# A change to a kernel

A Trainium2 kernel in raw Bass. Each change is traced through the code before it is run; then its result is given, and at the end why.

## The inputs

From the reference program:

~~~python
D_MODEL = 1024
BATCH = 1
SEQ = 256
DEPTH = 2
CHUNK = 64
Q_BLOCK = 128
MLA_HEADS = 8
MLA_NOPE = 64
MLA_ROPE = 32
MLA_V = 64
Q_LORA = 384
KV_LORA = 256
ROPE_THETA = 10000.0
SB_HEADS = 8
SB_DIM = 64
C_HEADS = 16
C_DIM = 64
LEFT_CHUNKS = 8
BAND = (LEFT_CHUNKS + 1) * CHUNK
REL_CLIP = 256
D_FF = -(-8 * D_MODEL // (3 * 256)) * 256
EVEN_IN = Q_LORA + KV_LORA + MLA_ROPE + 3 * SB_HEADS * SB_DIM
MIX_EVEN = MLA_HEADS * MLA_V + SB_HEADS * SB_DIM
MIX_ODD = C_HEADS * C_DIM
N_EVEN = (DEPTH + 1) // 2
N_ODD = DEPTH // 2
RMS_EPS = 1e-6
DEPTH_2 = 1
N_META = 16
D_CONV = D_MODEL
CONV_WIDTH = 31
N_HEADS = 8
HEAD_DIM = 128
N_KV_HEADS = 2
N_IDX_HEADS = 8
IDX_DIM = 64
TOPK_MAX = 256
D_FF_2 = 2816
FFN_CONV_WIDTH = 3
EPS = 1e-6
META_BONUS = 1e30
COLS = (
    2 * D_CONV,
    N_HEADS * HEAD_DIM,
    N_KV_HEADS * HEAD_DIM,
    N_KV_HEADS * HEAD_DIM,
    N_IDX_HEADS * IDX_DIM,
    IDX_DIM,
    N_IDX_HEADS,
    2 * D_MODEL,
)
D_IN_PROJ = sum(COLS)
def setup_inputs(seed=0):
    out = dict(first_inputs(seed))
    for name, value in second_inputs(seed + 1).items():
        if name != "x":
            out[name + "_2"] = value
    return out
def setup_inputs(seed=0):
    import zlib
    import numpy as np
    out = dict(_drawn_inputs(seed))
    spreads = {}
    factors = {'ev_g_cq': 5.797,
     'ev_g_ckv': 4.306,
     'od_rel_bias': 9.857,
     'conv_ln_g_2': 2.795,
     'conv_ln_b_2': 8.0,
     'conv_dw_b_2': 8.0,
     'ffn_dw_b_2': 8.0}
    for name, (base, spread) in spreads.items():
        noise = np.random.default_rng([zlib.crc32(name.encode()), seed]).standard_normal(out[name].shape)
        drawn = base * np.exp(spread * noise) if base else spread * noise
        out[name] = __import__('jax').numpy.asarray(drawn.astype(out[name].dtype))
    for name, factor in factors.items():
        out[name] = (out[name] * factor).astype(out[name].dtype)
    return out
~~~

## The kernel

This version passes the check below. Parts that the changes do not touch are left out, as marked.

~~~python
from contextlib import ExitStack
import numpy as np
import concourse.bass as bass
from concourse import mybir
F32 = mybir.dt.float32
F32R = mybir.dt.float32r
BF16 = mybir.dt.bfloat16
ACT = mybir.ActivationFunctionType
ALU = mybir.AluOpType
AX = mybir.AxisListType.X
P = 128
SEQ, D, META = 256, 1024, 16
T1, T2 = SEQ, SEQ + META
KT = D // P
DFF = 2816
FT = DFF // P
UC = 256
# ... lines 18 to 20 left out
MLA_H, NOPE, ROPE_D, VD = 8, 64, 32, 64
QL, KVL = 384, 256
SB_H, C_H, HD = 8, 16, 64
DH, KVH, IH, ID = 128, 2, 8, 64
# ... lines 25 to 28 left out
DOWN_WIDTHS = [n * UC for _ in range(D // UC) for _, n in DOWN_KT]
CK_W = 3 * P
# ... lines 31 to 36 left out
GAINS = {}
# ... lines 38 to 41 left out
def shape_constants():
# ... lines 43 to 56 left out
    parts = {
        "ident": np.eye(P), "ones": np.ones((P, T2)),
        "chunk_mask": np.where(k // CHUNK <= q // CHUNK, 0.0, NEG),
# ... lines 60 to 65 left out
    where, at = {}, 0
    for name, a in parts.items():
        where[name] = (at, a.shape[1])
        at += a.shape[1]
    return np.concatenate([a.astype(np.float32) for a in parts.values()], axis=1), where
def wait(eng, sem, value):
    if isinstance(value, int) and value <= 0:
        return
    eng.wait_ge(sem, value)
class Phase:
    def __init__(self, plan, units, body, group=1, dmas=None, peel=0, pairs=4, widths=None, first=0):
# ... lines 77 to 84 left out
        for n, d in enumerate(self.dmas):
# ... lines 86 to 111 left out
def build(nc, x, ev_w_in, ev_g_cq, ev_w_uq, ev_g_ckv, ev_w_ukv, ev_w_out, od_w_qkv, od_rel_bias,
# ... lines 113 to 118 left out
    def sem(name):
        if name not in sems:
            sems[name] = ctx.enter_context(nc.semaphore(name))
        return sems[name]
    def sb(name, shape, dt=F32, scope=None):
        return (scope or ctx).enter_context(nc.sbuf_tensor(name, shape, dt))
# ... lines 125 to 134 left out
    ffn_dw = sb("ffn_dw", [P, 2, 2 * FT * 2])
# ... lines 136 to 140 left out
    def c(name):
        at, n = where[name]
        return const[:, at:at + n]
# ... lines 144 to 146 left out
    with ExitStack() as s:
# ... lines 148 to 152 left out
        dw_rows = sb("dw_rows", [2 * 2 * FT, 2, P], scope=s)
# ... lines 154 to 176 left out
    with ExitStack() as s:
        a_hi = sb("a_hi", [P, FT, T1], F32R, scope=s)
        a_lo = sb("a_lo", [P, FT, T1], F32R, scope=s)
# ... lines 180 to 186 left out
    with ExitStack() as s:
        p3 = sb("p3", [P, 2, CK_W], scope=s)
        pt3 = sb("pt3", [P, 2, CK_W], scope=s)
        stat3 = sb("stat3", [P, 4, 4, 2], scope=s)
        with ExitStack() as t:
            qk_c = sb("qk_c", [P, 16, T1], scope=t)
        o3_hi = sb("o3_hi", [P, KT, T1], F32R, scope=s)
        o3_lo = sb("o3_lo", [P, KT, T1], F32R, scope=s)
        q_c, k_c = qk_c[:, 0:8, :], qk_c[:, 8:16, :]
        v_odd = sb("v_odd", [P, 2, KT, P], scope=s)
        q_pad_c = sb("q_pad_c", [P, 4, T1], scope=s)
        biased = sb("biased", [P, 2, CK_W], scope=s)
        bias_h = sb("bias_h", [P, C_H, 2 * P], scope=s)
    with ExitStack() as s:
        with ExitStack() as t:
            p4 = sb("p4", [P, 2, META + (META + P) + T2], scope=t)
        with ExitStack() as t:
# ... lines 204 to 243 left out
    ph_down0 = Phase(plan, 16, 8, group=4, widths=DOWN_WIDTHS)
# ... lines 245 to 260 left out
    for ph in plan["phases"]:
        widths += ph.widths
        for n, d in enumerate(ph.dmas):
# ... lines 264 to 268 left out
    def pairs_read(eng, ph):
        for n in range(4):
            wait(eng, pair_read[n], ph.used_after[n])
    def split_unit(ph, i, k):
        t = ph.u0 + (i * ph.body if isinstance(i, int) else 0) + k + AHEAD
        if isinstance(i, int):
# ... lines 275 to 277 left out
    def split_hi(ph, i, k):
        if (u := split_unit(ph, i, k)) is None:
            return
        turn, t, n = u
        nc.scalar.wait_ge(raw_landed[t % RAW], turn * (16 * ph.body // RAW) + landed[t])
        wait(nc.scalar, unit_done, turn * ph.body + (t - (RING - 1)))
        nc.scalar.activation(w_hi[t % RING][:, 0:n], raw[t % RAW][:, 0:n], ACT.Copy).then_inc(hi_done, 1)
    def split_lo(ph, i, k):
        if (u := split_unit(ph, i, k)) is None:
            return
        turn, t, n = u
        nc.vector.wait_ge(hi_done, turn * ph.body + (t + 1))
        nc.vector.tensor_tensor(w_lo[t % RING][:, 0:n], raw[t % RAW][:, 0:n], w_hi[t % RING][:, 0:n].bitcast(F32),
                                ALU.subtract).then_inc(lo_done, 1)
    prologue = Phase({"units": -AHEAD, "loads": [0] * RAW, "used": [0] * 4, "phases": []}, AHEAD, AHEAD)
    norm_at, norm_n = {}, [0, 0, 0]
    for name, nk, nsq in (("mix0", KT, 0), ("cq", 3, 3), ("ckv", 2, 2), ("ffn0", KT, KT), ("mix1", KT, KT),
# ... lines 295 to 297 left out
        norm_n[1] += 0 if name in ("ffn0", "mix1", "ffn1") else nk
# ... lines 299 to 303 left out
        for kt in range(nk):
            square(src(kt), kt, n)
        norm_finish_act(name, nk, cols, dim, split)
    def norm_finish_act(name, nk, cols, dim, split=None):
        one, at, _ = norm_at[name]
# ... lines 309 to 315 left out
        if split is not None:
            norm_round_act(at, nk, n, split[0])
    def norm_round_act(at, nk, n, hi):
        for kt in range(nk):
            nc.scalar.wait_ge(sem("un_done"), at + kt + 1)
            nc.scalar.activation(hi(kt), work[:, kt, 0:n], ACT.Copy).then_inc(sem("xh_done"), 1)
    def norm_pe(name, nk, n):
        at = norm_at[name][2]
        for kt in range(nk):
            nc.tensor.wait_ge(sem("sq_done"), at + kt + 1)
# ... lines 326 to 328 left out
    LATE = {"ffn0": ("ffn", 0), "mix1": ("mix", KT), "ffn1": ("ffn", KT)}
    folded, count = {}, 0
    for name in ("ffn0", "mix1", "ffn1", "final", "ffn2", "final2"):
        folded[name] = count
        count += 3 if name in LATE else 2
    def fold_squares(name, n):
        for j in (1, 2, 3) if name in LATE else (1, 2):
            nc.gpsimd.wait_ge(sem("sq_done"), norm_at[name][2] + 2 * j + 2)
            wait(nc.gpsimd, sem("sq_folded"), folded[name] + j - 1)
            first = paired(work)[:, 0, :, 0:n]
            nc.gpsimd.tensor_tensor(first, first, paired(work)[:, j, :, 0:n], ALU.add).then_inc(sem("sq_folded"), 1)
# ... lines 340 to 361 left out
    for name, nk in (("mix0", KT), ("cq", 3), ("ckv", 2), ("o0", KT), ("ffn0", KT), ("mix1", KT),
# ... lines 363 to 366 left out
    def norm_dve(name, src, gain, nk, n, split=None, into=None, roots=None):
# ... lines 368 to 374 left out
        for kt in range(nk):
            dst = work[:, kt, 0:n] if into is None else into(kt)
            nc.vector.scalar_tensor_tensor(out=dst, in0=src(kt), scalar=gains[:, g0 + kt:g0 + kt + 1],
                                           in1=rstd[:, 0:n] if roots is None else roots, op0=ALU.mult,
# ... lines 379 to 399 left out
        hi, lo = pw(w_hi[s], nk, n), pw(w_lo[s], nk, n)
# ... lines 401 to 403 left out
        hi, lo = pw(w_hi[s], nk, n), pw(w_lo[s], nk, n)
# ... lines 405 to 418 left out
    def two_tiles(ph, i, k, n, xh, xl, ready=None):
# ... lines 420 to 433 left out
    def down_unit(name, ph, i, k):
        s, p = begin_unit(ph, i, k)
        k0, nk = DOWN_KT[k % 4]
        if k < 4:
            nc.tensor.wait_ge(sem("ffn_lo"), 2 + FFN[name] + (k0 + nk + 1) // 2)
# ... lines 439 to 445 left out
    class Attention:
# ... lines 447 to 489 left out
        def P(self, e, b, key=None):
            _, nq, keys = self.blocks[b]
            at = self.cols[b] + (0 if key is None else sum(n for _, n in keys[:key]))
            n = sum(n for _, n in keys) if key is None else keys[key][1]
            return self.p[0:nq, e % 2, at:at + n]
        def pt_ps(self, e, b, key):
            _, nq, keys = self.blocks[b]
            bank, at = self.tcols[b][key]
            return ps[0:keys[key][1], self.pt_banks[e % len(self.pt_banks)][bank], at:at + nq]
        def PT(self, e, b, key):
            _, nq, keys = self.blocks[b]
            bank, at = self.tcols[b][key]
            return self.pt[0:keys[key][1], e % 2, 512 * bank + at:512 * bank + at + nq]
        def O(self, e, b):
            return ps[0:self.blocks[b][1], self.o_banks[e % 2], b * self.dv:(b + 1) * self.dv]
        def transposes(self, n, e):
            nc.tensor.wait_ge(sem("at_p"), n + (self.base + 1))
            wait(nc.tensor, sem("at_ptc"), n + (self.base + 1 - len(self.pt_banks)))
            for b, (_, nq, keys) in enumerate(self.blocks):
# ... lines 509 to 511 left out
        def values(self, n, e, v):
            nc.tensor.wait_ge(sem("at_ptc"), n + (self.base + 1))
            wait(nc.tensor, sem("at_oev"), n + (self.base - 1))
            for b, (_, nq, keys) in enumerate(self.blocks):
# ... lines 516 to 534 left out
        def exps(self, n, e, scale, src):
# ... lines 536 to 541 left out
            for b, (_, nq, _) in enumerate(self.blocks):
# ... lines 543 to 553 left out
        def outputs(self, n, e):
            nc.scalar.wait_ge(sem("at_o"), n + (self.base + 1))
            nc.scalar.wait_ge(sem("at_rsum"), n + (self.soft + 1))
            for b, (_, nq, _) in enumerate(self.blocks):
# ... lines 558 to 578 left out
        def maxima(self, n, e, scale, src):
            wait(nc.vector, sem("at_p"), n + (self.base - 3))
            for b, (_, nq, _) in enumerate(self.blocks):
# ... lines 582 to 585 left out
            nc.vector.tensor_scalar(self.stat[:, e, 1, 0:nb], self.stat[:, e, 0, 0:nb], -scale,
                                    None, ALU.mult).then_inc(sem("at_neg"), 1)
        def normalise(self, n, e):
# ... lines 589 to 598 left out
            for b, (_, nq, _) in enumerate(self.blocks):
                a = nc.vector.tensor_scalar(self.o(n, b), self.O(e, b), self.stat[0:nq, e, 3, b:b + 1],
                                            None, ALU.mult)
            a.then_inc(sem("at_oev"), 1)
        def dve(self, scale, src, before=None, between=None):
# ... lines 604 to 638 left out
    def masked_scores(att, e, b, terms, mask):
        out_ap = att.S(e, b)
        for t, (lhs, rhs) in enumerate(terms):
            nc.tensor.matmul(out_ap, lhs, rhs, start=t == 0, stop=False)
        _, nq, keys = att.blocks[b]
        own = sum(n for _, n in keys[:-1])
        return nc.tensor.matmul(out_ap[:, own:own + nq], ident_b[0:nq, 0:nq], mask[0:nq, 0:nq],
                                start=False, stop=True)
    def mla_scores(att, i, e, n):
        nc.tensor.wait_ge(sem("pad_done"), n + (att.base + 1))
        for b, (q0, nq, keys) in enumerate(att.blocks):
# ... lines 650 to 654 left out
    def pair_scores(q, kk, mask):
        def scores(att, i, e, n):
            nc.tensor.wait_ge(sem("pad_done"), n + (att.base + 1))
            for b, (q0, nq, keys) in enumerate(att.blocks):
# ... lines 659 to 663 left out
        vv = v.rearrange("p b (n d) -> p b n d", d=d)
        return lambda n, e, b, key: vv[:, key, n, :]
    GROUPS = 2 * KT
# ... lines 667 to 676 stand in the diff
    def half_bank(p):
        return ps[:, p, :].rearrange("p (t n) -> p t n", t=2)
    def qkv_banks(k):
# ... lines 680 to 685 left out
    CK_SPANS = ((0, P), (P, CK_W))
    def rope_pe(rot, tiles, n, first, banks):
        for t, x_ap in enumerate(tiles):
# ... lines 689 to 691 left out
    def rope_dve(tiles, cos, sin, n, first, tmp, banks):
        def add(t):
            nc.vector.wait_ge(sem("rope_sin"), first + t + 1)
            nc.vector.tensor_tensor(tiles[t], rot(t), tmp[:, (first + t) % 2, 0:n], ALU.add).then_inc(sem("rope_done"), 1)
        def rot(t):
            return ps[:, banks[(first + t) % len(banks)], 0:n]
        for t, x_ap in enumerate(tiles):
            nc.vector.wait_ge(sem("rot_done"), first + t + 1)
            wait(nc.vector, sem("rope_done"), first + t - 1)
            nc.vector.tensor_tensor(tmp[:, (first + t) % 2, 0:n], x_ap, cos, ALU.mult)
            nc.vector.tensor_tensor(rot(t), rot(t), sin, ALU.mult).then_inc(sem("rope_sin"), 1)
            if t:
                add(t - 1)
        add(len(tiles) - 1)
# ... lines 706 to 715 left out
    def turn_pe(o, blocks, n):
        for js, bank in turn_groups(n):
            for at, j in enumerate(js):
                for b, (q0, nq, _) in enumerate(blocks):
                    mm = nc.tensor.transpose(bank[:, at * n + q0:at * n + q0 + nq], o(b, j),
                                             ident[0:nq, 0:nq])
            mm.then_inc(sem("turned"), len(js))
    def turn_act(first, n, hi, skip=0):
# ... lines 724 to 727 left out
    def turn_dve(name, n, hi, lo, skip=0):
# ... lines 729 to 735 left out
    def residual_dve(ph, cols, group=1, late=None, roots=None):
        n = cols.stop - cols.start
        for i, k in ph.steps(nc.vector):
            split_lo(ph, i, k)
            if k % group == group - 1:
# ... lines 741 to 743 left out
                if roots is not None:
                    for t in range(2):
                        out_ap = ps[:, 2 * p + t, 0:n]
                        nc.vector.tensor_tensor(out_ap, out_ap, roots, ALU.mult).then_inc(sem("down_scaled"), 1)
                for t in range(2):
# ... lines 749 to 751 left out
                    nc.vector.tensor_tensor(hv, hv, ps[:, 2 * p + t, 0:n], ALU.add)\
                        .then_inc(pair_read[p] if t else sem("half_added"), 1)
                if late is not None:
                    for t in range(2):
                        late_lo(late, j, t)
# ... lines 757 to 761 left out
    def late_lo(name, j, t):
# ... lines 763 to 765 left out
        nc.vector.scalar_tensor_tensor(out=paired(u_lo)[:, j, t, 0:T1], in0=paired(h)[:, j, t, C1], scalar=gain,
                                       in1=paired(u_hi)[:, j, t, 0:T1].bitcast(F32), op0=ALU.mult, op1=ALU.subtract)\
            .then_inc(sem("xl_done"), 1)
    def scaled(out_ap, src):
        return nc.vector.tensor_tensor(out_ap, src, rstd[:, 0:T1].unsqueeze(1).to_broadcast([P, 2, T1]), ALU.mult)
    def splits_act(ph):
        for i, k in ph.steps(nc.scalar):
            split_hi(ph, i, k)
    def residual_act(ph, cols, group=1, late=None):
        n = cols.stop - cols.start
        before = 4 * [ph_out0, ph_down0, ph_out1, ph_down1, ph_merge, ph_down2].index(ph)
# ... lines 777 to 784 left out
        def late_part(i, k, j):
            for t in range(2):
                added(i, k, j, t)
                late_hi(late, j, t)
            for t in range(2):
                squares(j, t)
        one_behind = late is not None and group == 1
        for i, k in ph.steps(nc.scalar):
            split_hi(ph, i, k)
# ... lines 794 to 796 left out
            elif k % group == group - 1:
                j = i * ph.groups + k // group
                if late is not None:
# ... lines 800 to 807 left out
        for i, k in ph.steps(nc.tensor):
            two_tiles(ph, i, k, n, xh, xl, split if k == 0 else None)
    FFN = {"ffn0": 0, "ffn1": FT // 2, "ffn2": FT}
    DOWNS = [ph_down0, ph_down1]
    def ffn_act(name, ph):
        for i, k in ph.steps(nc.scalar):
            split_hi(ph, i, k)
            j, s, p = i * 2 + k // 2, (k // 2) % 2, ph.pair(k)
            if isinstance(i, int) and i == k == 0:
                late_roots(name)
                nc.scalar.preload_act_table_set("silu_and_others")
            if k % 2 == 0:
                nc.scalar.wait_ge(pair_read[p], ph.used_before(i, k) + 1)
                nc.scalar.activation(act_g[:, s], act_g[:, s], ACT.Silu).then_inc(sem("silu_done"), 1)
            else:
                nc.scalar.wait_ge(pair_read[p], ph.used_before(i, k) + 1)
                nc.scalar.activation(paired(a_hi)[:, j], act_a[:, s], ACT.Copy).then_inc(sem("ffn_hi"), 1)
    def ffn_lo(name, j, s):
        nc.vector.wait_ge(sem("ffn_hi"), j + (FFN[name] + 1))
        nc.vector.tensor_tensor(paired(a_lo)[:, j], act_a[:, s], paired(a_hi)[:, j].bitcast(F32), ALU.subtract)\
            .then_inc(sem("ffn_lo"), 1)
    def ffn_dve(name, ph):
        for i, k in ph.steps(nc.vector):
            split_lo(ph, i, k)
            j, s, p = i * 2 + k // 2, (k // 2) % 2, ph.pair(k)
            nc.vector.wait_ge(unit_done, ph.unit(i, k) + 1)
            if k % 2 == 0:
                if isinstance(i, int) and i == k == 0:
                    nc.vector.wait_ge(sem("rstd_done"), norm_at[name][0] + 1)
                scaled(act_g[:, s], pair_ap(p, T1)).then_inc(pair_read[p], 1)
                continue
            nc.vector.wait_ge(sem("silu_done"), j + (FFN[name] + 1))
            nc.vector.wait_ge(sem("ffn_lo"), j + (FFN[name] + 1))
            nc.vector.tensor_tensor(act_a[:, s], pair_ap(p, T1), act_g[:, s], ALU.mult)\
                .then_inc(pair_read[p], 1)
            ffn_lo(name, j, s)
    def ffn_pe(ph, n, name):
        for i, k in ph.steps(nc.tensor):
            late = name in LATE and isinstance(i, int) and i == 0
# ... lines 847 to 853 stand in the diff
        for i, k in ph.steps(nc.tensor):
            down_unit(name, ph, i, k)
    def column_units(w, per):
        def unit(i, k):
            if isinstance(i, int):
# ... lines 859 to 870 left out
    def load(ph, i, k, src, nk=KT, n=UC):
# ... lines 872 to 887 left out
    def _(sp):
        def load_rows():
            rows = sem("rows_landed")
            for name, src in (("mix", g_mix), ("ffn", g_ffn), ("final", g_final.unsqueeze(0)), ("cq", ev_g_cq),
                              ("ckv", ev_g_ckv), ("mix2", mix_norm_g_2), ("ln_g", conv_ln_g_2),
                              ("ln_b", conv_ln_b_2), ("dw_b", conv_dw_b_2), ("ffn2", ffn_norm_g_2),
                              ("final2", final_norm_g_2.unsqueeze(0))):
                at, n = GAINS[name]
                nc.sync.dma_start(gain_rows[at:at + n, :], src.rearrange("a (r p) -> (a r) p", p=P)).then_inc(rows, 16)
            taps = ffn_dw_w_2[0]
            nc.sync.dma_start(dw_rows[:, 0, :], taps[0:2].rearrange("w (t p) -> (w t) p", p=P)).then_inc(rows, 16)
            nc.sync.dma_start(dw_rows[0:2 * FT, 1, :], taps[2].rearrange("(t p) -> t p", p=P)).then_inc(rows, 16)
            nc.sync.dma_start(dw_rows[2 * FT:, 1, :], ffn_dw_b_2[0].rearrange("(t p) -> t p", p=P)).then_inc(rows, 16)
# ... lines 901 to 907 left out
        for k in range(9):
# ... lines 909 to 912 left out
            elif k == 2:
# ... lines 914 to 916 left out
                for r in range(4):
                    at = P + r * ROPE_D
                    nc.sync.dma_start(v[:, :, at:at + ROPE_D], u[:, :, rope_col:b_col]).then_inc(landed_sem, 16)
# ... lines 920 to 941 left out
        load_down(ph_down0, w_down[0])
# ... lines 943 to 951 left out
        v, u, at = pw(slot, KT, 2 * ID + IH), w.rearrange("(k p) n -> p k n", p=P), 2 * D + 8 * UC
        for r in range(2):
            nc.sync.dma_start(v[:, :, r * ID:(r + 1) * ID], u[:, :, at:at + ID]).then_inc(landed_sem, 16)
        nc.sync.dma_start(v[:, :, 2 * ID:], u[:, :, at + ID:at + ID + IH]).then_inc(landed_sem, 16)
        for k in range(2):
            load(ph_idx, 0, 1 + k, u[:, :, at - (2 - k) * UC:at - (1 - k) * UC])
        load_columns(ph_proj, w[:, 2 * D:2 * D + 6 * UC])
        gate_col = at + ID + IH
# ... lines 960 to 973 left out
    def _(pool):
# ... lines 975 to 981 left out
        def rope_part(i, e):
            if isinstance(i, int) and i == e == 0:
                pool.wait_ge(sem("rope_done"), 3)
            rows = slice(32 * e, 32 * e + 32)
            return nc.gpsimd.tensor_copy(q_pad_r[rows, e, :], q_rope[rows, i, :])
# ... lines 987 to 997 stand in the diff
        pool.wait_ge(sem("v_zeroed"), 1)
# ... lines 999 to 1009 stand in the diff
            wait(pool, sem("ck_scores"), n - 3)
# ... lines 1011 to 1025 stand in the diff
        for n, t in enumerate((cin[:, :, 0:CONV_W - 1], stat4[:], q_cur[:])):
            nc.gpsimd.memset(t, 0.0).then_inc(sem("zeroed"), 1)
            pool.wait_ge(sem("zeroed"), 4 + n)
# ... lines 1029 to 1043 left out
        fold_squares("ffn2", NF)
        fold_squares("final2", T1)
    @block.scalar
    def _(act):
# ... lines 1048 to 1058 left out
        split_hi(prologue, 0, 0)
        norm_round_act(0, KT, T1, u_h(T1))
        split_hi(prologue, 0, 1)
        for i, k in ph_in.steps(act):
            split_hi(ph_in, i, k)
# ... lines 1064 to 1094 left out
        for i, k in ph_lat.steps(act):
            split_hi(ph_lat, i, k)
# ... lines 1097 to 1134 left out
        residual_act(ph_out0, C1, late="ffn0")
        ffn_act("ffn0", ph_ffn0)
        act.preload_act_table_set("natural_log_exp_and_others")
        residual_act(ph_down0, C1, group=4, late="mix1")
        def ck_v(k):
# ... lines 1140 to 1143 left out
            for b in range(2):
                src = qkv_banks(k)[:, b, :].rearrange("p (j e d) -> p j e d", j=2, e=2)
                for e, v in enumerate((v_even, v_odd)):
# ... lines 1147 to 1149 left out
        def ck_exps(n):
            act.wait_ge(sem("ck_neg"), n + 1)
            wait(act, sem("ck_pt"), n - 1)
            wait(act, sem("ck_rsum"), n - 3)
            for b, (lo, hi) in enumerate(CK_SPANS):
                a = nc.scalar.activation(p3[:, n % 2, lo:hi], biased[:, n % 2, lo:hi], ACT.Exp,
                                         bias=stat3[:, n % 4, 1, b:b + 1], accum_out=stat3[:, n % 4, 2, b:b + 1])
            a.then_inc(sem("ck_p"), 1)
        def ck_copies(n):
            act.wait_ge(sem("ck_pt"), n + 1)
            wait(act, sem("ck_o"), n - 1)
            nc.scalar.activation(pt3[:, n % 2, :], ps[:, 5, 0:CK_W], ACT.Copy).then_inc(sem("ck_ptc"), 1)
        def ck_out_hi(j):
            act.wait_ge(sem("ck_o"), 2 * j + 2)
            nc.scalar.activation(o3_hi[:, j, :], ps[:, 6 + j % 2, 0:T1], ACT.Copy).then_inc(sem("xh_done"), 1)
        for x in range(CK_END):
            if (k := CK_STARTS.get(x)) is not None and k < 14:
                if k and k % 3 == 0:
                    ck_v(k - 1)
# ... lines 1169 to 1181 stand in the diff
                    act.wait_ge(pair_read[ph_out1.pair(j)], ph_out1.used_before(0, j) + 1)
                else:
                    act.wait_ge(sem("half_added"), 8 + j + 1)
# ... lines 1185 to 1188 left out
        split_hi(ph_out1, 0, 2)
        for j in range(3):
            out1_hi(j)
        split_hi(ph_out1, 0, 3)
# ... lines 1193 to 1200 left out
        for kt in range(KT):
# ... lines 1202 to 1214 left out
        for i, k in ph_conv.steps(act):
            split_hi(ph_conv, i, k)
# ... lines 1217 to 1223 left out
        for i, k in ph_idx.steps(act):
            split_hi(ph_idx, i, k)
# ... lines 1226 to 1236 left out
        for i, k in ph_proj.steps(act):
            split_hi(ph_proj, i, k)
# ... lines 1239 to 1254 left out
        for i, k in ph_gate.steps(act):
            split_hi(ph_gate, i, k)
# ... lines 1257 to 1260 left out
        def gate_b(n):
            if n % 2 and n // 2 < ph_gate_b.units:
                split_hi(ph_gate_b, 0, n // 2)
# ... lines 1264 to 1274 left out
        for i, k in ph_wo.steps(act):
            split_hi(ph_wo, i, k)
# ... lines 1277 to 1284 left out
        for kt in range(KT):
# ... lines 1286 to 1290 left out
        for kt in range(KT):
# ... lines 1292 to 1304 left out
        for i, k in ph_ffn2.steps(act):
            split_hi(ph_ffn2, i, k)
# ... lines 1307 to 1311 left out
            for t in range(2):
                tile = j * 2 + (t + (k % 2) * FT)
                dst = (cva if k % 2 == 0 else cvb)[:, s, t, :]
                a = nc.scalar.activation(dst, ps[:, 2 * p + t, 0:T1], ACT.Identity,
                                         scale=ffn_dw[:, 0, bass.ds(tile, 1)], bias=ffn_dw[:, 1, bass.ds(tile + 2 * FT, 1)])
            a.then_inc(sem("f2_tap0"), 1)
            if k % 2:
# ... lines 1319 to 1321 left out
                if k == 3 or isinstance(i, int) and i == ph_ffn2.turns:
# ... lines 1323 to 1331 left out
    def _(pe):
# ... lines 1333 to 1342 left out
        for n in range(2):
            rows = 4 * FT
# ... lines 1345 to 1367 left out
        for i, k in ph_lat.steps(pe):
# ... lines 1369 to 1385 left out
            if k == 1:
                pe.wait_ge(sem("tables_landed"), 16)
                pairs_read(pe, ph_in)
# ... lines 1389 to 1391 left out
        pairs_read(pe, ph_lat)
# ... lines 1393 to 1400 left out
        down_pe("ffn0", ph_down0)
        def ck_scores(n):
            k = 3 * (n // 4) + 1
            pe.wait_ge(pair_read[ph_qkv.pair(k)], ph_qkv.used_before(0, k) + 1)
            pe.wait_ge(sem("ck_pad"), n + 1)
            wait(pe, sem("ck_biased"), n - 1)
            nc.tensor.matmul(ck_bank(n)[:, 0:P], q_pad_c[:, n % 4, 0:P], k_c[:, n // 2, 0:P], start=True, stop=True)
# ... lines 1408 to 1414 stand in the diff
            mm.then_inc(sem("ck_pt"), 1)
        def ck_values(n):
            j, k, v = n // 2, 3 * (n // 4) + 2, v_odd if n % 2 else v_even
            pe.wait_ge(pair_read[ph_qkv.pair(k)], ph_qkv.used_before(0, k) + 1)
            pe.wait_ge(sem("tok_copied"), 1)
            pe.wait_ge(sem("ck_ptc"), n + 1)
            if j >= 2:
                pe.wait_ge(sem("xl_done"), split_at["o1"] + j - 1)
            out_ap = ps[:, 6 + j % 2, 0:T1]
            every, later = (out_ap, v[:, 0, j, :], pt3[:, n % 2, 0:T1]), (out_ap[:, P:T1], v[:, 1, j, :], pt3[:, n % 2, T1:CK_W])
# ... lines 1425 to 1436 stand in the diff
            if k == 2:
                pe.wait_ge(pair_read[0], ph_qkv.used_before(0, 0) + 1)
            out = qkv_banks(k)
            hi, lo = pw(w_hi[s], KT, UC), pw(w_lo[s], KT, UC)
            if k == 0:
                for kt in range(KT):
                    pe.wait_ge(sem("xl_done"), split_at["mix1"] + kt + 1)
# ... lines 1444 to 1447 left out
            else:
                for t in range(2):
                    cols = slice(t * P, (t + 1) * P)
                    for kt in range(KT):
                        ck_steps(ck_start(k) + t * KT + kt)
# ... lines 1453 to 1458 left out
            if k == 0:
                late_sums("mix1")
            elif k == 1:
                pe.wait_ge(sem("rstd_done"), norm_at["mix1"][0] + 1)
# ... lines 1463 to 1472 left out
        for k in range(3):
            begin_unit(ph_out1, 0, k)
            for t in range(2):
# ... lines 1476 to 1479 left out
                elif k == 1:
                    pe.wait_ge(sem("ck_biased"), C_H - 1)
                elif t == 0:
                    pe.wait_ge(sem("ck_biased"), C_H)
                else:
                    pe.wait_ge(sem("xl_done"), split_at["o1"] + KT - 1)
                for kt in range(KT - 2):
                    ck_steps(ck_start(12 + k) + t * (KT - 2) + kt)
                    pe.wait_ge(sem("xl_done"), split_at["o1"] + kt + 1)
                    out1_group(k, kt, t)
        for kt in (KT - 2, KT - 1):
# ... lines 1491 to 1496 stand in the diff
        begin_unit(ph_out1, 0, 3)
        pe.wait_ge(sem("ck_ptc"), C_H)
# ... lines 1499 to 1510 left out
        for i, k in ph_idx.steps(pe):
# ... lines 1512 to 1516 left out
            for b, x0 in enumerate((META, META + P)):
# ... lines 1518 to 1520 left out
        for i, k in ph_proj.steps(pe):
# ... lines 1522 to 1530 left out
            if k == 0:
                pairs_read(pe, ph_idx)
                pairs_read(pe, ph_conv)
# ... lines 1534 to 1544 left out
        for i, k in ph_gate.steps(pe):
            two_tiles(ph_gate, i, k, NF, uh_f, ul_f)
            if k < len(Q_ROPES):
                pairs_read(pe, ph_proj)
# ... lines 1549 to 1551 left out
        pairs_read(pe, ph_gate)
        pe.wait_ge(sem("rope_done"), 18)
        pe.wait_ge(sem("pick_ready"), 1)
        def dsa_scores(att, i, e, n):
            pe.wait_ge(sem("pad_done"), n + (att.base + 1))
            for b, (q0, nq, keys) in enumerate(att.blocks):
# ... lines 1558 to 1562 left out
        def dsa_values(n, e, b, key):
            kv = (n // 4) if isinstance(n, int) else n // 4
# ... lines 1565 to 1570 left out
        pairs_read(pe, ph_gate_b)
# ... lines 1572 to 1596 left out
        pairs_read(pe, ph_down2)
# ... lines 1598 to 1605 left out
    def _(dve):
# ... lines 1607 to 1611 left out
        dve.sem_inc(sem("ffn_lo"), 2)
# ... lines 1613 to 1619 left out
        for b in range(2):
            a = nc.vector.tensor_scalar(x_diag[:, b, :], ident, x_stat[:, 2, b:b + 1], None, ALU.mult)
        a.then_inc(sem("diag_ready"), 1)
        split_lo(prologue, 0, 0)
        dve.wait_ge(sem("rows_turned"), 1)
        nc.vector.tensor_copy(gains[:], ps[:, 0, 0:GAIN_ROWS])
        nc.vector.tensor_copy(ffn_dw[:], ps[:, 1:3, 0:4 * FT])
# ... lines 1627 to 1632 left out
        for n, name in enumerate(("ident", "chunk_mask", "before_mask", "seen_mask")):
            a = nc.vector.tensor_copy(masks[:, n, :], c(name))
        a.then_inc(sem("consts_ready"), 1)
        split_lo(prologue, 0, 1)
        for i, k in ph_in.steps(dve):
            split_lo(ph_in, i, k)
# ... lines 1639 to 1644 left out
        for i, k in ph_lat.steps(dve):
            split_lo(ph_lat, i, k)
# ... lines 1647 to 1652 left out
        def softplus_sums(n, e):
# ... lines 1654 to 1657 left out
            nc.vector.scalar_tensor_tensor(out=st[:, 2, :], in0=z, scalar=0.0, in1=st[:, 0, :], op0=ALU.max, op1=ALU.add)\
# ... lines 1659 to 1661 left out
            for b, (_, _, keys) in enumerate(BLOCKS1):
                lo, hi = stk.cols[b], stk.cols[b] + sum(m for _, m in keys)
                rev = lambda t: t[:, lo:hi][:, ::-1]
                a = nc.vector.tensor_tensor_scan(rev(st[:, 3, :]), wide_ones[:, 0:hi - lo], rev(st[:, 2, :]), 0.0,
                                                 ALU.mult, ALU.add)
# ... lines 1667 to 1682 left out
        residual_dve(ph_out0, C1, late="ffn0")
        ffn_dve("ffn0", ph_ffn0)
        residual_dve(ph_down0, C1, group=4, late="mix1", roots=rstd[:, 0:T1])
        def ck_qk(k):
            p = ph_qkv.pair(k)
            dve.wait_ge(unit_done, ph_qkv.unit(0, k) + 1)
            dve.wait_ge(sem("rstd_done"), norm_at["mix1"][0] + 1)
# ... lines 1690 to 1693 left out
        def ck_maxima(n):
            dve.wait_ge(sem("ck_scores"), n + 1)
            dve.wait_ge(sem("bias_masked"), 1)
            wait(dve, sem("ck_p"), n - 1)
            for lo, hi in CK_SPANS:
                a = nc.vector.scalar_tensor_tensor(out=biased[:, n % 2, lo:hi][:, ::-1], in0=ck_bank(n)[:, lo:hi][:, ::-1],
                                                   scalar=HD ** -0.5, in1=bias_h[:, n, 0:hi - lo], op0=ALU.mult, op1=ALU.add)
            a.then_inc(sem("ck_biased"), 1)
            dve.wait_ge(sem("ck_biased"), n + 1)
            for b, (lo, hi) in enumerate(CK_SPANS):
                a = nc.vector.reduce_max(stat3[:, n % 4, 0, b:b + 1], biased[:, n % 2, lo:hi], AX)
# ... lines 1705 to 1714 stand in the diff
                .then_inc(sem("xl_done"), 1)
        for x in range(CK_END):
            if (k := CK_STARTS.get(x)) is not None and 0 < k <= 12 and k % 3:
# ... lines 1718 to 1730 stand in the diff
            for t in range(2):
                hv = paired(h)[:, j, t, C1]
                nc.vector.tensor_tensor(hv, hv, out1_bank(j, t), ALU.add).then_inc(pair_read[p] if t else sem("half_added"), 1)
# ... lines 1734 to 1738 left out
        split_lo(ph_out1, 0, 2)
# ... lines 1740 to 1745 left out
        split_lo(ph_out1, 0, 3)
# ... lines 1747 to 1752 left out
        def conv(steps):
            for _ in range(steps):
# ... lines 1755 to 1761 left out
                for tile in (2 * j, 2 * j + 1):
# ... lines 1763 to 1765 left out
                    nc.vector.scalar_tensor_tensor(out=work[:, tile, 0:NF], in0=src, scalar=tap, in1=work[:, tile, 0:NF],
                                                   op0=ALU.mult, op1=ALU.add).then_inc(sem("conv_tap"), 1)
        for i, k in ph_conv.steps(dve):
            split_lo(ph_conv, i, k)
            if k >= 2:
                conv(5 if k in (4, 6) else 4)
            if k % 2:
# ... lines 1773 to 1775 left out
                nc.vector.tensor_tensor(paired(cin)[:, k // 2, :, CONV_W - 1:], pair_ap(p, T2), sg4[:, (k // 2) % 2],
                                        ALU.mult).then_inc(pair_read[p], 1)
        for i, k in ph_idx.steps(dve):
            split_lo(ph_idx, i, k)
# ... lines 1780 to 1796 left out
        for i, k in ph_proj.steps(dve):
            split_lo(ph_proj, i, k)
# ... lines 1799 to 1802 left out
            if k == 2:
                for n in range(IH):
                    dve.wait_ge(sem("idx_relu"), n + 1)
                    wait(dve, sem("idx_acc"), n)
                    for b, lo, hi in spans:
                        if n == 0:
                            a = nc.vector.tensor_scalar(acc[:, lo:hi], dots(0)[:, lo:hi], wi[:, b, 0:1], None, ALU.mult)
                        else:
                            a = nc.vector.scalar_tensor_tensor(out=acc[:, lo:hi], in0=dots(n % 2)[:, lo:hi],
                                                               scalar=wi[:, b, n:n + 1], in1=acc[:, lo:hi],
                                                               op0=ALU.mult, op1=ALU.add)
                    a.then_inc(sem("idx_acc"), 1)
                dve.wait_ge(sem("idx_acc"), IH)
                for lo, hi in ((META, 144), (288, 416)):
                    nc.vector.tensor_tensor(acc[:, lo:hi], acc[:, lo:hi], c("seen_mask"), ALU.add)
# ... lines 1818 to 1822 left out
        for i, k in ph_gate.steps(dve):
            split_lo(ph_gate, i, k)
# ... lines 1825 to 1830 left out
        for b, lo, hi in spans:
# ... lines 1832 to 1835 left out
        for b, lo, hi in spans:
            nc.vector.reduce_sum(need[:, b - 1:b], above[:, lo:hi], AX)
            a = nc.vector.tensor_tensor_scan(left[:, lo:hi], wide_ones[:, 0:hi - lo], equal[:, lo:hi], 0.0, ALU.mult, ALU.add)
        link(a)
        link(nc.vector.tensor_scalar(need[:], need[:], -1.0, float(TOPK), ALU.mult, ALU.add))
        for b, lo, hi in spans:
            a = nc.vector.scalar_tensor_tensor(out=left[:, lo:hi], in0=left[:, lo:hi], scalar=need[:, b - 1:b],
                                               in1=equal[:, lo:hi], op0=ALU.is_le, op1=ALU.mult)
        link(a)
        link(nc.vector.tensor_tensor(left, left, above, ALU.add))
        link(nc.vector.tensor_scalar(left, left, -NEG, NEG, ALU.mult, ALU.add))
        for lo, hi in ((META, 144), (288, 416)):
            a = nc.vector.tensor_tensor(left[:, lo:hi], left[:, lo:hi], c("seen_mask"), ALU.add)
        link(a)
        nc.vector.tensor_copy(pick[:], left).then_inc(sem("pick_ready"), 1)
        def gate_b(n):
            if n % 2 and n // 2 < ph_gate_b.units:
                conv(6)
                split_lo(ph_gate_b, 0, n // 2)
# ... lines 1855 to 1859 left out
        for i, k in ph_wo.steps(dve):
            split_lo(ph_wo, i, k)
            if k == 3:
                dve.wait_ge(sem("ln_rstd"), 1)
                for kt in range(KT):
                    nc.vector.tensor_tensor(work[:, kt, 0:NF], work[:, kt, 0:NF], rstd[:, 0:NF], ALU.mult).then_inc(sem("ln_scaled"), 1)
# ... lines 1866 to 1869 left out
            nc.vector.tensor_tensor(hv, pair_ap(p, NF), hv, ALU.mult).then_inc(pair_read[p], 1)
            if k == 0:
                dve.wait_ge(sem("ln_sum"), 1)
                link(nc.vector.tensor_scalar(log_ms[:, 0:NF], ps[:, 7, 0:NF], 1.0 / D, None, ALU.mult))
# ... lines 1874 to 1880 left out
        for kt in range(KT):
            ln_lo(kt)
        dve.wait_ge(sem("xl_done"), split_at["ln"] + KT)
        for i, k in ph_pw.steps(dve):
            split_lo(ph_pw, i, k)
            p = ph_pw.pair(k)
            dve.wait_ge(unit_done, ph_pw.unit(i, k) + 1)
            nc.vector.tensor_tensor(paired(work)[:, k, :, 0:NF], pair_ap(p, NF), paired(gates)[:, k], ALU.mult)\
# ... lines 1889 to 1891 left out
            nc.vector.tensor_tensor(paired(work)[:, k, :, 0:NF], paired(work)[:, k, :, 0:NF], paired(gates)[:, 4 + k], ALU.add)\
# ... lines 1893 to 1899 left out
        for i, k in ph_ffn2.steps(dve):
            split_lo(ph_ffn2, i, k)
            if k == 2:
                ffn_lo("ffn2", i * 2, 0)
# ... lines 1904 to 1916 left out
            if k % 2:
                dve.wait_ge(sem("f2_silu"), j + 1)
                dve.wait_ge(pair_read[p], ph_ffn2.used_before(i, k) + 1)
                dve.wait_ge(sem("ffn_lo"), j + (FFN["ffn2"] + 1))
                nc.vector.tensor_tensor(act_a[:, s], act_g[:, s], cvb[:, s], ALU.mult).then_inc(sem("f2_mul"), 1)
# ... lines 1922 to 1950 left out
~~~

## The check

Each version is built for the chip and then run in the instruction-level simulator with its race detector on. The run must end, and the outputs must be finite and agree with the reference within bounds. A version can fail by a data race, a semaphore race, a deadlock, NaN or inf, wrong values, a read of memory that it has not written, or a refusal by the build. The simulator fills memory that was never written with NaN and refuses most reads of bytes that still belong to an earlier tile.

## Change 1, to the kernel above

~~~diff
--- before.py
+++ after.py
@@ -667,10 +667,8 @@
     EARLY = 2 * (KT - 2)
     def ck_start(k):
         return GROUPS * k if k < 12 else GROUPS * 12 + EARLY * (k - 12)
-    CK_HEADS = [GROUPS * (3 * (n // 4) + 2) + 8 + (12 if n < 12 else 8) * (n % 4) for n in range(C_H)]
-    CK_TURNS = [at + (18 if n < 12 else 15) for n, at in enumerate(CK_HEADS)]
-    CK_VALUES = [at + 4 for at in CK_TURNS]
-    CK_END = CK_VALUES[-1] + 4
+    CK_SLOTS = [38 + 12 * n if n <= 12 else 182 + 11 * (n - 12) for n in range(C_H + 1)] + [230]
+    CK_END = CK_SLOTS[-1] + 4
     CK_STARTS = {ck_start(k): k for k in range(15)}
     def due(table, x, late=0):
         return [n for n, at in enumerate(table) if at + late == x]
@@ -847,7 +845,7 @@
             if late and k == 3:
                 nc.tensor.wait_ge(sem("ln_done"), norm_at[name][0] + 1)
             two_tiles(ph, i, k, n, u_h(n), u_l(n), name if k == 0 else None)
-            if late and k == 0:
+            if late and k == 1:
                 late_sums(name)
     def down_pe(name, ph):
         wait(nc.tensor, pair_read[3], ph.used_after[3])
@@ -987,11 +985,17 @@
         pad_heads(mla, q_nope, q_pad, rope_part)
         pad_heads(stk, q_b, q_pad)
         fold_squares("ffn0", T1)
-        fold_squares("mix1", T1)
-        pairs_read(pool, ph_down0)
+        pool.wait_ge(sem("ffn_lo"), 2 + FT // 2)
         rel = bass.AP(tensor=od_rel_bias.tensor, offset=od_rel_bias.offset + 1 + P,
                       ap=[[1, P], [513, C_H], [1, 2 * P]])
         nc.gpsimd.dma_start(bias_h[:], rel).then_inc(sem("bias_landed"), 16)
+        pool.wait_ge(sem("bias_landed"), 16)
+        own = bias_h[:, :, 0:P]
+        nc.gpsimd.tensor_tensor(own, own, c("chunk_mask")[:, ::-1].unsqueeze(1).to_broadcast([P, C_H, P]), ALU.add)\
+            .then_inc(sem("bias_masked"), 1)
+        pool.wait_ge(sem("bias_masked"), 1)
+        fold_squares("mix1", T1)
+        pairs_read(pool, ph_down0)
         nc.gpsimd.memset(q_pad_c[:], 0.0).then_inc(sem("zeroed"), 1)
         pool.wait_ge(sem("zeroed"), 3)
         nc.gpsimd.memset(v_odd[:], 0.0).then_inc(sem("v_zeroed"), 1)
@@ -999,11 +1003,6 @@
         pool.wait_ge(sem("ss_done"), norm_at["mix1"][0] + 1)
         nc.gpsimd.memset(v_even, 0.0).then_inc(sem("v_zeroed"), 1)
         pool.wait_ge(sem("v_zeroed"), 2)
-        pool.wait_ge(sem("bias_landed"), 16)
-        own = bias_h[:, :, 0:P]
-        nc.gpsimd.tensor_tensor(own, own, c("chunk_mask")[:, ::-1].unsqueeze(1).to_broadcast([P, C_H, P]), ALU.add)\
-            .then_inc(sem("bias_masked"), 1)
-        pool.wait_ge(sem("bias_masked"), 1)
         def ck_pad(n):
             k = 3 * (n // 4)
             pool.wait_ge(pair_read[ph_qkv.pair(k)], ph_qkv.used_before(0, k) + 1)
@@ -1011,15 +1010,8 @@
             rows = slice(64 * (n % 2), 64 * (n % 2) + 64)
             nc.gpsimd.tensor_copy(q_pad_c[rows, n % 4, :], q_c[rows, n // 2, :]).then_inc(sem("ck_pad"), 1)
             pool.wait_ge(sem("ck_pad"), n + 1)
-        ck_pad(0)
         for n in range(C_H):
-            if n + 1 < C_H:
-                ck_pad(n + 1)
-            pool.wait_ge(sem("ck_rsum"), n + 1)
-            for b, (lo, hi) in enumerate(CK_SPANS):
-                nc.gpsimd.tensor_scalar(p3[:, n % 2, lo:hi], p3[:, n % 2, lo:hi], stat3[:, n % 4, 3, b:b + 1], None, ALU.mult)\
-                    .then_inc(sem("ck_norm"), 1)
-                pool.wait_ge(sem("ck_norm"), 2 * n + b + 1)
+            ck_pad(n)
         fold_squares("ffn1", T1)
         fold_squares("final", T1)
         pairs_read(pool, ph_down1)
@@ -1169,13 +1161,13 @@
                 split_hi(ph_qkv if k < 12 else ph_out1, 0, k if k < 12 else k - 12)
                 if k == 0:
                     late_roots("mix1")
-            for n in due(CK_HEADS, x, 5):
+            for n in due(CK_SLOTS, x):
+                if n >= 3 and n % 2:
+                    ck_out_hi((n - 3) // 2)
+                if 1 <= n <= C_H:
+                    ck_copies(n - 1)
+            for n in due(CK_SLOTS[:C_H], x, 5):
                 ck_exps(n)
-            for n in due(CK_TURNS, x, 1):
-                ck_copies(n)
-            for n in due(CK_VALUES, x, 1):
-                if n % 2:
-                    ck_out_hi(n // 2)
         def out1_hi(j):
             for t in range(2):
                 if t:
@@ -1408,7 +1400,7 @@
             nc.tensor.matmul(ck_bank(n)[:, P:CK_W], q_pad_c[:, n % 4, P:T1], k_c[:, n // 2, :], start=True, stop=True)\
                 .then_inc(sem("ck_scores"), 1)
         def ck_turns(n):
-            pe.wait_ge(sem("ck_norm"), 2 * n + 2)
+            pe.wait_ge(sem("ck_norm"), n + 1)
             wait(pe, sem("ck_ptc"), n)
             for at in range(0, CK_W, P):
                 mm = nc.tensor.transpose(ps[:, 5, at:at + P], p3[:, n % 2, at:at + P], ident)
@@ -1425,12 +1417,13 @@
             nc.tensor.matmul(*(later if n % 2 else every), start=n % 2 == 0, stop=False)
             nc.tensor.matmul(*(every if n % 2 else later), start=False, stop=n % 2 == 1).then_inc(sem("ck_o"), 1)
         def ck_steps(x):
-            for n in due(CK_TURNS, x):
-                ck_turns(n)
-            for n in due(CK_VALUES, x):
-                ck_values(n)
-            for n in due(CK_HEADS, x):
-                ck_scores(n)
+            for n in due(CK_SLOTS, x):
+                if n >= 2:
+                    ck_values(n - 2)
+                if n < C_H:
+                    ck_scores(n)
+                if 1 <= n <= C_H:
+                    ck_turns(n - 1)
         uh, ul = u_h(T1), u_l(T1)
         for i, k in ph_qkv.steps(pe):
             s, p = begin_unit(ph_qkv, i, k)
@@ -1491,6 +1484,8 @@
             pe.wait_ge(sem("xl_done"), split_at["o1"] + kt + 1)
             for k in range(3):
                 for t in range(2):
+                    if kt == KT - 2:
+                        ck_steps(ck_start(15) + 2 * k + t)
                     mm = out1_group(k, kt, t)
                 if kt == KT - 1:
                     mm.then_inc(unit_done, 1)
@@ -1705,10 +1700,13 @@
             a.then_inc(sem("ck_max"), 1)
             dve.wait_ge(sem("ck_max"), n + 1)
             nc.vector.tensor_scalar(stat3[:, n % 4, 1, :], stat3[:, n % 4, 0, :], -1.0, None, ALU.mult).then_inc(sem("ck_neg"), 1)
-        def ck_rsum(n):
+        def ck_scaled(n):
             dve.wait_ge(sem("ck_p"), n + 1)
-            wait(dve, sem("ck_norm"), 2 * (n - 3))
             nc.vector.reciprocal(stat3[:, n % 4, 3, :], stat3[:, n % 4, 2, :]).then_inc(sem("ck_rsum"), 1)
+            dve.wait_ge(sem("ck_rsum"), n + 1)
+            for b, (lo, hi) in enumerate(CK_SPANS):
+                a = nc.vector.tensor_scalar(p3[:, n % 2, lo:hi], p3[:, n % 2, lo:hi], stat3[:, n % 4, 3, b:b + 1], None, ALU.mult)
+            a.then_inc(sem("ck_norm"), 1)
         def ck_out_lo(j):
             dve.wait_ge(sem("xh_done"), split_at["o1"] + j + 1)
             nc.vector.tensor_tensor(o3_lo[:, j, :], ps[:, 6 + j % 2, 0:T1], o3_hi[:, j, :].bitcast(F32), ALU.subtract)\
@@ -1718,13 +1716,13 @@
                 ck_qk(k - 1)
             if (k := CK_STARTS.get(x - 6)) is not None and k < 14:
                 split_lo(ph_qkv if k < 12 else ph_out1, 0, k if k < 12 else k - 12)
-            for n in due(CK_HEADS, x, 1):
+            for n in due(CK_SLOTS[:C_H], x):
                 ck_maxima(n)
-            for n in due(CK_HEADS, x, 9):
-                ck_rsum(n)
-            for n in due(CK_VALUES, x, 2):
-                if n % 2:
-                    ck_out_lo(n // 2)
+            for n in due(CK_SLOTS, x, 3):
+                if n >= 3 and n % 2:
+                    ck_out_lo((n - 3) // 2)
+            for n in due(CK_SLOTS[:C_H], x, 8):
+                ck_scaled(n)
         def out1_added(j):
             p = ph_out1.pair(j)
             dve.wait_ge(unit_done, ph_out1.unit(0, j) + 1)
~~~

### Trace

1. The diff in order.
 - Tables: CK_HEADS, CK_TURNS and CK_VALUES become one table CK_SLOTS of 18 entries. CK_END becomes 234.
 - ffn_pe: `late_sums` moves from after k == 0 to after k == 1.
 - Pool: the `bias_h` DMA and the mask add move ahead of `fold_squares("mix1")` and `pairs_read(pool, ph_down0)`. They now follow `wait_ge(sem("ffn_lo"), 2 + FT // 2)`. The normalising loop on p3 is removed.
 - Scalar: `ck_copies` and `ck_out_hi` (bank 5, banks 6/7, o3_hi) are rescheduled.
 - PE: the `ck_norm` threshold becomes n + 1, the order within `ck_steps` changes, and slots are added at ck_start(15).
 - Vector: `ck_scaled` takes over p3 and increments `ck_norm` once per head. `ck_maxima` and `ck_out_lo` are rescheduled.

2. Slot values. n = 0..12 gives 38, 50, ..., 182. n = 13..16 gives 193, 204, 215, 226. The last is 230. The final PE range is ck_start(15) = 192 + 36 = 228 through 233, so `ck_values(15)` at slot 230 is issued at k = 1, t = 0 of the KT-2 pass. No slot is dropped.

3. Do q, k and v arrive in time? Head 0 at 38 lies in unit 2, and `ck_qk(1)` runs at x = 32. `ck_values(0)` is at slot 62, and `ck_v(2)` runs at 48. Head 8 at 134 needs unit 7, handled at 128; its values at 158 need unit 8, handled at 144. Head 12 at 182 needs unit 10, handled at 176; its values at 204 need unit 11, handled at 192. Each producer precedes its consumer.

4. p3 rotation. `ck_exps(n)` writes p3[n%2] after `ck_pt` >= n-1, so the transposes of head n-2 have read it. `ck_scaled(n)` waits `ck_p` >= n+1, then `ck_rsum` >= n+1, before scaling. PE then waits `ck_norm` >= n+1. The single increment is on the second of two in-order Vector instructions. For n = 0 the counts are 1, 1, 1; for n = 15 they are 16, 16, 16. The removed `ck_norm` wait guarded stat3[..., 3, ...] against Pool reads; those reads are now Vector's own, and its wait `ck_p` >= n+1 covers the ones of head n-4, through the `ck_pt` wait of `ck_exps(n)` and the `ck_norm` wait of `ck_turns(n-2)`.

5. Bank 5 and banks 6/7. `ck_turns(n)` waits `ck_ptc` >= n, so the copy of head n-1 is out of bank 5. `ck_out_hi(j)` at slot 2j+3 needs `ck_o` >= 2j+2, given by `ck_values(2j+1)` in the same slot. A later pair waits `xl_done` for j-2 before it writes the bank again. For j = 7 the slot is 230 and the matching Vector part is at 233, below CK_END = 234.

6. Question: can the out1 waits block? For k = 1 a printed branch waits `ck_biased` >= 15, which needs scores(14), now at slot 204 = ck_start(13), the first step of k = 1, t = 0. If that branch covers t = 0, PE waits for its own later work. The preceding conditions (lines 1476 to 1479) are left out and may take k = 1, t = 0 elsewhere. At t = 1 (x = 210) the wait is satisfiable. For k = 2, t = 0 the count 16 needs scores(15) at 215, before 216. This place stays undecided.

7. Question: who owns the bytes of `bias_h` when its DMA starts? The old DMA followed `pairs_read(pool, ph_down0)`, meaning the down projection had finished. The new one follows `ffn_lo` >= 2 + 11 = 13. The Vector engine adds 2 at the start and 11 in ffn0, so 13 means that a_hi and a_lo have been fully written. It says nothing about PE having read them.

8. Layout from the printed scopes, per partition, from the common base. The ffn scope starts with a_hi: 22*256*4 = 22528 B, then a_lo at 22528..45056. The scope at p3 opens after that one closes, so it starts at the same base:
 - p3 3072, pt3 3072, stat3 128, reaching 6272.
 - qk_c 16384, released at once; o3_hi and o3_lo, 8192 each, lie in the same bytes, reaching 22656.
 - v_odd 2*8*128*4 = 8192, reaching 30848.
 - q_pad_c 4096, reaching 34944.
 - biased 3072, reaching 38016.
 - bias_h 16*256*4 = 16384, covering 38016..54400.

 The overlap with a_lo is 38016..45056, 7040 B. It starts at offset 15488 in a_lo, so it covers part of tile 15 and all of tiles 16 to 21. Small alignment padding would not remove it. No allocation is omitted between p3 and bias_h.

9. Are those tiles still read? `ph_down0` has 16 units in groups of 4; DOWN_WIDTHS repeats the DOWN_KT spans for each of four column blocks. `down_unit` waits, for k < 4, on `2 + FFN[name] + (k0 + nk + 1) // 2`, reaching 13 for the last span. That span of the first block therefore becomes ready at the same count that releases the Pool DMA, and the other three column blocks read the high tiles later still. The matmul lines are left out, but these waits and FT = 22 leave no other source for the `ffn_lo` data.

10. Does another line order them? On Pool before the DMA stand `fold_squares("ffn0")` and the new `ffn_lo` wait. Neither follows any down0 matmul. The Trainium skill's DMA page gives the completion semaphore as the ordering a kernel author has, and its architecture page calls unsynchronised engines on the same memory a real hazard. `bias_landed` orders only the mask add after the DMA. `pairs_read(pool, ph_down0)` now comes after both writes. The DMA and the add `own = bias_h[:, :, 0:P]` can write a_lo while PE reads it.

11. Remaining places. The mask add has two SBUF inputs at the same start partition and a broadcast view, as before. `ck_maxima` still waits `bias_masked` >= 1. `late_sums` after k = 1 precedes the `ln_done` wait at k = 3; its bank and threshold lines are left out. q_pad_c and v_odd are still zeroed after `pairs_read`, so they stay safe.

12. Weighing. The unordered write of bias_h over live a_lo tiles follows from printed sizes and waits, and it arises during down0, before the attention schedule where the step 6 hang could occur. Wrong values would be its consequence, but the race detector should report the access first. Forecast: a data race between the `bias_h` DMA and the down0 matmul reads of a_lo.

Verdict before the run: it fails with a data race (chance of passing: 8 in 100).

### Result

The version failed with a data race.

~~~text
RaceCondition: Single-core race (core 0)
READ(a_lo) without proper synchronization with prior op WRITE(bias_h) that updates bias_landed to 16, but this READ only waited on bias_landed >= 0. The prior op is SDMA packets on SWDGE queue 0 (qPoolDynamic) engines 0,1,2,3,4,5,6,7,8,9,10,11,12,13,14,15 (#0 on engine 0).
Prior Instruction I-757 :  PL DMACopy wait:S[ffn_lo]>=13 out=[dt.float32@bias_h_set:[[4096, 128], [256, 16], [1, 256]]] in=[dt.float32@in_od_rel_bias_set+129:[[1, 128], [513, 16], [1, 256]]] queue=qPoolDynamic mode=Copy oob_is_err=True cce_op=AluOpType.bypass single_packet=False ant_dge_precooked=False  update:S[bias_landed]+=16
Current Instruction I-4533 :  PE Matmult out=[dt.float32@ps_set:[[4096, 128], [1, 256]]] in=[dt.float32r@a_lo_set+3840:[[5632, 128], [1, 256]], dt.float32r@w_hi1_set+768:[[2048, 128], [1, 128]]] start_tensor_calc=False stop_tensor_calc=False tile_size=(128, 128) tile_position=(0, 0) 
~~~

## Trying a fix

Steps 7 to 10 already found this fault. The message's `WRITE(bias_h)` on qPoolDynamic waits only `ffn_lo`>=13, and the PE matmul I-4533 still reads `a_lo` at element 3840, tile 15. A repair can put `pairs_read(pool, ph_down0)` before the DMA and mask add. Moving `bias_h` would need unprinted space totals.

~~~diff
--- before.py
+++ after.py
@@ -986,5 +986,6 @@
         pad_heads(stk, q_b, q_pad)
         fold_squares("ffn0", T1)
-        pool.wait_ge(sem("ffn_lo"), 2 + FT // 2)
+        fold_squares("mix1", T1)
+        pairs_read(pool, ph_down0)
         rel = bass.AP(tensor=od_rel_bias.tensor, offset=od_rel_bias.offset + 1 + P,
                       ap=[[1, P], [513, C_H], [1, 2 * P]])
@@ -995,6 +996,4 @@
             .then_inc(sem("bias_masked"), 1)
         pool.wait_ge(sem("bias_masked"), 1)
-        fold_squares("mix1", T1)
-        pairs_read(pool, ph_down0)
         nc.gpsimd.memset(q_pad_c[:], 0.0).then_inc(sem("zeroed"), 1)
         pool.wait_ge(sem("zeroed"), 3)
~~~

The DMA and the mask add now follow the reads of every down0 pair, which follow the matmuls that read a_lo; the version before the change relied on the same guard. The mix1 folds keep their place before it, and no count changes. The main risk is the hidden wait of step 6: if `ck_biased` >= 15 also covers k = 1, t = 0, PE deadlocks. The bank use likely puts it at t = 1, so a pass is expected. Chance of passing: 82 in 100.

The patched version passed the check.

The pass confirms that, while `bias_h` lies over `a_lo`, it is enough that the down projection's reads come before the `bias_h` write; the patched version was not run on a chip. The patch cures the fault but gives up the load and mask add during the down projection. As in the change, the memsets of `q_pad_c` and `v_odd` come after the waits for both, which they did not do in the kernel above. A place for `bias_h` past live tiles might keep the early load. The forecast's placing of the `ck_biased` branch guessed at left-out lines.

## Why change 1 failed

The deciding rule is that a writer must wait for the old tenant's last reader. It comes from the shared layout in the code and from the message. Before the change, `pairs_read(pool, ph_down0)` stood ahead of the DMA and held it until the down projection had been read out.

A chip could be harmed (not run): the DMA could replace activations that later matmuls still read, and the Trainium skill's overview calls unsynchronised access to the same memory a real hazard.

The trace in hindsight. The forecast was right, and for the real cause. Steps 7 to 10 decided it: 13 as a write count, the overlap, tile 15 as the first one hit, and no line that orders PE's reads.

Step 6 left a possible hang at `ck_biased` >= 15 open, resting on left-out lines. The patched version leaves those lines and the new slots as they were and ran to the end, so that hang is absent in the simulator. The `late_sums` move, which step 11 left partly unseen, also passed there in the change's own order. Step 9 inferred the down0 reads from waits, the matmul lines being left out; the message shows such a read.

To carry over. When a DMA into a scoped buffer is moved earlier, add up the byte ranges of the closed scope it reuses and check that the new wait covers the last read of those bytes, not just their last write.
